# A change to a kernel

A Trainium2 kernel in raw Bass. Each change is traced through the code before it is run; then its result is given, and at the end why.

## The inputs

From the reference program:

~~~python
D_MODEL = 1024
BATCH = 1
SEQ = 256
DEPTH = 1
HEAD_DIM = 64
DIL_GROUPS = ((128, 1), (512, 4), (2048, 16))
N_DIL_GROUPS = 3
A_HEADS_PER_GROUP = 4
A_HEADS = N_DIL_GROUPS * A_HEADS_PER_GROUP
A_WIDTH = A_HEADS * HEAD_DIM
A_OUT = A_HEADS_PER_GROUP * HEAD_DIM
SB_HEADS = 8
SB_WIDTH = SB_HEADS * HEAD_DIM
BLOCK = 128
ROPE_THETA = 10000.0
MEM_LEN = 256
X_HEADS = 4
X_HEAD_DIM = 128
X_WIDTH = X_HEADS * X_HEAD_DIM
D_FF = ((8 * D_MODEL // 3 + 127) // 128) * 128
CONV_WIDTH = 3
EPS = 1e-6
IN_COLS = 3 * A_WIDTH + 3 * SB_WIDTH + 2 * D_MODEL
DEPTH_2 = 2
CHUNK = 64
D_POOL = D_MODEL // 4
POOL_WINDOWS = (2, 4, 8, 16)
N_POOL_GROUPS = len(POOL_WINDOWS)
POOL_GROUP = D_POOL // N_POOL_GROUPS
D_GMLP = 3 * D_MODEL // 8
GMLP_HEADS = 4
GMLP_HEAD_DIM = D_GMLP // GMLP_HEADS
GMLP_BLOCK = 128
D_CONV = D_MODEL - D_POOL - D_GMLP
CONV_WIDTH_2 = 31
D_MIX = D_POOL + D_GMLP + D_CONV
D_IN = D_POOL + 2 * D_GMLP + 2 * D_CONV
D_FF_2 = 2816
N_EXPERTS = 8
TOP_K = 2
def setup_inputs(seed=0):
    out = dict(first_inputs(seed))
    for name, value in second_inputs(seed + 1).items():
        if name != "x":
            out[name + "_2"] = value
    return out
def setup_inputs(seed=0):
    import zlib
    import numpy as np
    out = dict(_drawn_inputs(seed))
    spreads = {}
    factors = {'b_gate': 8.0,
     'ln_x_g': 4.219,
     'ln_mem_g': 7.967,
     'ln_ffn_g': 6.452,
     'conv_b': 8.0,
     'gm_norm_g_2': 3.542,
     'conv_ln_b_2': 3.648,
     'conv_pw_b_2': 2.989}
    for name, (base, spread) in spreads.items():
        noise = np.random.default_rng([zlib.crc32(name.encode()), seed]).standard_normal(out[name].shape)
        drawn = base * np.exp(spread * noise) if base else spread * noise
        out[name] = __import__('jax').numpy.asarray(drawn.astype(out[name].dtype))
    for name, factor in factors.items():
        out[name] = (out[name] * factor).astype(out[name].dtype)
    return out
~~~

## The kernel

This version passes the check below. Parts that the changes do not touch are left out, as marked.

~~~python
from collections import namedtuple
from contextlib import ExitStack
import numpy as np
import concourse.bass as bass
from concourse import mybir
F = mybir.dt.float32
FR = mybir.dt.float32r
I32 = mybir.dt.int32
ALU = mybir.AluOpType
ACT = mybir.ActivationFunctionType
AX = mybir.AxisListType.X
CAP = 128
SMALL = 64
# ... lines 14 to 28 left out
CCOL = {}
# ... lines 30 to 34 left out
def shape_constants(cap):
# ... lines 36 to 51 left out
        for b, (tb, sb) in enumerate(((0, 0), (1, 0), (1, 1))):
# ... lines 53 to 68 left out
    c["iota"] = np.tile(np.where(p < cap, p, -5000)[None, :], (128, 1))
# ... lines 70 to 72 left out
    c["eidx"] = np.tile(e[None, :] * 1.0, (128, 1))
    return np.concatenate([np.asarray(c[n], np.float32).reshape(128, k) for n, k in CONSTS], axis=1)
EVENTS = (
# ... lines 76 to 82 left out
    "sg sig mixp mix_sum mix_hi mix_lo xadd sq l_turn l_hi l_lo "
    "q xs xs_max xs_exp xs_p xt xt_ev xav "
# ... lines 85 to 91 stand in the diff
GROUPS = {"qk": 2, "va": 2, "va2": 2, "qkb": 2, "vb": 2, "xk": 2, "xv": 2, "ga": 2, "gb": 2, "bra": 8, "brb": 4,
          "wo": 4, "xq": 2, "xo": 4, "ug": 2, "uv": 2, "ud": 4, "mc": 2, "mv": 2, "mu": 2, "ma": 2, "mo0": 4,
# ... lines 94 to 97 left out
    def wait_ge(self, sem, value):
        if self.passed.get(sem.name, 0) < value:
            self.passed[sem.name] = value
            self.e.wait_ge(sem, value)
# ... lines 102 to 105 left out
        self.order, self.at = list(order), 0
    def take(self):
        b = self.order[self.at % len(self.order)]
        self.at += 1
        return b
# ... lines 111 to 121 left out
def program(nc, x, mem, consts, w, out, cap):
    ctx = ExitStack()
    with ctx:
        S = Events(*[ctx.enter_context(nc.semaphore(f"s_{n}")) for n in EVENTS])
        def at(name, shape, off, dt=F):
# ... lines 127 to 143 left out
        X = at("X", [128, 2, 1024], b0)
# ... lines 145 to 204 left out
        py = at("py", [128, 2, 256], ph + 59 * KB)
# ... lines 206 to 216 left out
        rr = at("rr", [128, 512], ph + 15 * KB)
        flag = at("flag", [128, 16], ph + 17 * KB, I32)
        lgT = at("lgT", [128, 256], ph + 12 * KB)
        Pm = at("Pm", [128, 2, 256], ph + 18 * KB, FR)
# ... lines 221 to 223 left out
        yH = at("yH", [128, 1024], ph + 30 * KB, FR)
        yL = at("yL", [128, 1024], ph + 34 * KB, FR)
        sg = [at(f"sg{i}", [128, 512], ph + 38 * KB + 4 * KB * i) for i in range(2)]
        hh = [at(f"hh{i}", [128, 512], ph + 40 * KB + 4 * KB * i) for i in range(2)]
        iota, before, tie, eidx = c2[:, 0:128], c2[:, 128:256], c2[:, 256:320], c2[:, 320:328]
        tie4 = tie.rearrange("p (e j) -> p e j", e=8)
# ... lines 230 to 232 left out
        gate = rr[:, 16:32].rearrange("p (t e) -> p t e", t=2)
        sel = rr[:, 32:48].rearrange("p (t e) -> p t e", t=2)
        pos = rr[:, 48:64].rearrange("p (t e) -> p t e", t=2)
        num, m1, z1 = rr[:, 64:72], rr[:, 72:74], rr[:, 74:76]
        A4 = rr[:, 128:256].rearrange("p (t e j) -> p t e j", t=2, e=8)
        B4 = rr[:, 256:384].rearrange("p (t e j) -> p t e j", t=2, e=8)
        rank, capv, ids = rr[:, 400:407], rr[:, 408:416], rr[:, 416:423]
        hot7 = rr[:, 424:473].rearrange("p (j e) -> p j e", j=7)
        posn = rr[:, 474:488].rearrange("p (t j) -> p t j", t=2)
        gaten = rr[:, 488:502].rearrange("p (t j) -> p t j", t=2)
# ... lines 243 to 248 left out
        PmS = at("PmS", [128, 2, 256], ph + 6 * KB, FR)
# ... lines 250 to 308 left out
            if l == 0:
                add_ffn(w["ffn_wg_2"][0], w["ffn_wu_2"][0], 0, w["ffn_wd_2"][0])
# ... lines 311 to 318 stand in the diff
                    j, i = chunks[c]
                    for name in ("moe_wg_2", "moe_wu_2"):
# ... lines 321 to 349 left out
        def prod(n, g=-1):
            return group_end[n][g]
# ... lines 352 to 382 left out
        def depth(n):
            return 3 if first_wide - 3 <= n < first_moe else 2
        pairs = [[0], [1, 2], [3, 4]]
        ends = [order.index((j, 6)) for j in range(8)]
# ... lines 387 to 400 stand in the diff
            return first_moe + idx + 6 * c + (4 if c < 55 else 0)
# ... lines 402 to 408 stand in the diff
            def slab(c, idx):
                if idx < 4:
                    return main_end + idx + (6 * c - 2 if c else 0)
# ... lines 412 to 424 stand in the diff
        its = [(j, tb) for j in range(4) for tb in range(2)]
        XS = 128.0 ** -0.5
# ... lines 427 to 440 left out
        def tensor(e):
# ... lines 442 to 444 left out
            def claim(b, *by):
                for sem, value in emptied[b]:
                    t.wait_ge(sem, value)
                emptied[b] = by
                return banks[b]
# ... lines 450 to 564 left out
            def attention_a():
                for i in range(len(its) + 2):
# ... lines 567 to 589 left out
                    if i >= 2:
# ... lines 591 to 595 left out
                        pairs = [(g, sb) for g in range(3) for sb in range(tb + 1)]
# ... lines 597 to 928 left out
            def routing():
# ... lines 930 to 940 left out
                mm.then_inc(S.logit, 1)
                b = bank["lg"] = ring.take()
                t.wait_ge(S.route_a, 2)
# ... lines 944 to 946 left out
                mm.then_inc(S.logit, 1)
                b = bank["rank"] = ring.take()
                t.wait_ge(S.route, 2)
                t.wait_ge(S.in_rt, 32)
                o = claim(b, (S.route, 3))
                e.matmul(o[:, 0:8], before, sel[:, 0, :], start=True, stop=True)
                e.matmul(o[:, 8:16], before, sel[:, 1, :], start=True, stop=False)
                e.matmul(o[:, 8:16], ones, sel[:, 0, :], start=False, stop=True).then_inc(S.logit, 1)
                bank["num"] = 0
                o = claim(0, (S.route, 6))
                e.matmul(o[:, 0:8], ones, sel[:, 0, :], start=True, stop=False)
                e.matmul(o[:, 0:8], ones, sel[:, 1, :], start=False, stop=True).then_inc(S.logit, 1)
            def mixture():
# ... lines 960 to 966 stand in the diff
                            o_ = 256 * jj + 128 * tb
# ... lines 968 to 974 stand in the diff
                        for q in range(3):
                            mm = e.transpose(o[:, 128 * q:128 * q + 128],
                                             PmS[:, tb, 64 * q:64 * q + 128].bitcast(F), ident)
                        mm.then_inc(S.pick_turn, 1)
# ... lines 979 to 1003 stand in the diff
                    o_ = 256 * max(j - 1, 0) % 512 + 128 * tb
                    return Pt[((j + 1) // 2) % 2][:, o_:o_ + 128]
                def scatter(j, tb, half):
                    b = bank["out", j, tb, half] = ring.take()
                    if j < 5:
                        t.wait_ge(S.ye_lo, 2 * j + 2)
                        t.wait_ge(S.pt, (j + 1) // 2 + 1)
                        o = claim(b, (S.moe_add, back_no[j, tb, half]))
                        e.matmul(o[:, :], placed(j, tb), yH[:, 512 * half:512 * half + 512], start=True, stop=False)
                        e.matmul(o[:, :], placed(j, tb), yL[:, 512 * half:512 * half + 512], start=False,
                                 stop=True).then_inc(S.scat, 1)
# ... lines 1015 to 1021 stand in the diff
                def turn_hidden(q):
                    j = order[q][0]
# ... lines 1024 to 1029 left out
                def rows_by(n, o, j, s):
                    if j < 5:
                        H, Lo = pieces(n)
                        t.wait_ge(S.lo, cut(n))
                        t.wait_ge(S.xg_hi, eviction((j + 1) // 2, 2 * s + 1, max(j - 1, 0) % 2))
                        t.wait_ge(S.xg_lo, eviction((j + 1) // 2, 2 * s + 1, max(j - 1, 0) % 2))
# ... lines 1036 to 1086 left out
                for c in range(len(order) + 1):
                    if c < len(order):
                        j, i = order[c]
                        for which in range(2):
                            b = bank["gu", c, which] = ring.take()
                            o = claim(b, (S.h if which else S.silu, c + 1))
                            for s in range(2):
# ... lines 1094 to 1103 stand in the diff
                            if i == 2:
                                turn_picks(p)
# ... lines 1106 to 1108 left out
                        if c == 7:
                            t.wait_ge(S.flag, 2)
                            flags["pe"] = e.value_load(flag[0:1, 0:1], min_val=0, max_val=1)
                    if c > 0:
                        for s in range(2):
                            down_by(slab_of(c - 1, 4 + s), c - 1, s)
                            for j, tb, half in back.get((c, s), ()):
# ... lines 1116 to 1133 stand in the diff
                    b = bank["pick again", p] = misc.take()
                    t.wait_ge(S.pick, B.picks(p))
                    o = claim(b, (S.pt, B.pair0 + p + 1))
                    for j in B.pairs[p]:
                        for tb in range(2):
                            o_ = 256 * (j % 2) + 128 * tb
                            mm = e.transpose(o[:, o_:o_ + 128],
                                             Pm[:, tb, 128 * (j % 2):128 * (j % 2) + 128].bitcast(F), ident)
                    mm.then_inc(S.pick_turn, 1)
                def collect(p, n, low):
                    b = bank["xg again", p, n, low] = misc.take()
                    src = tokL if low else tokH
                    width = 128 * len(B.pairs[p])
                    t.wait_ge(S.lrow if low else S.trh, 2 * (n // 2) + 2)
# ... lines 1148 to 1153 left out
                    mm.then_inc(S.gath_lo if low else S.gath_hi, 1)
                def placed(j, tb):
                    o_ = 256 * (j % 2) + 128 * tb
                    return Pt[(B.pair0 + j // 2) % 2][:, o_:o_ + 128]
                def scatter(j, tb, half):
                    b = bank["out again", j, tb, half] = misc.take()
                    t.wait_ge(S.ye_lo, B.y0 + 2 * j + 2)
                    t.wait_ge(S.pt, B.pair0 + j // 2 + 1)
                    o = claim(b, (S.moe_add, B.add0 + 4 * j + 2 * tb + half + 1))
                    e.matmul(o[:, :], placed(j, tb), yH[:, 512 * half:512 * half + 512], start=True, stop=False)
                    e.matmul(o[:, :], placed(j, tb), yL[:, 512 * half:512 * half + 512], start=False,
                             stop=True).then_inc(S.scat, 1)
# ... lines 1166 to 1177 left out
                for c in range(len(B.chunks) + 1):
# ... lines 1179 to 1203 left out
                    if c > 0:
                        q = c - 1
                        j, i = B.chunks[q]
                        for s in range(2):
                            n = B.slab(q, 4 + s)
                            H, Lo = pieces(n)
                            order = [(k, half) for k in range(2) for half in range(2)]
                            if (i, s) == (6, 1):
                                order = [(k, half) for half in range(2) for k in range(2)]
# ... lines 1213 to 1262 left out
        def scalar(e):
            a = Port(e)
            steps, done = [0], [1]
            def step(ins):
                steps[0] += 1
                ins.then_inc(S.act_step, 1)
                return steps[0]
# ... lines 1270 to 1288 left out
            def take(n):
                hi_to(n + depth(n))
# ... lines 1291 to 1518 left out
            def ffn(f):
# ... lines 1520 to 1555 left out
                for i in range(12):
                    G, V = fb[i % 2], fb[2 + i % 2]
                    if i == 3:
                        if f == 0:
                            a.wait_ge(S.xadd, 8)
                            row_load(grow[:, :], w["ln_f_g"], 1024, S.in_grow)
                            c0, width = CCOL["band"]
                            load(band[:, :, :].rearrange("p g t -> p (g t)"), consts[:, c0:c0 + width], S.in_band)
                            layer_loads(0)
                        else:
# ... lines 1566 to 1571 left out
                            c0 = CCOL["iota"][0]
# ... lines 1573 to 1693 left out
            def mixture():
# ... lines 1695 to 1713 left out
                def evict_few(n):
                    a.wait_ge(S.gath_s, n + 1)
                    copy(xgS[:, 2 * n:2 * n + 2, :], banks[bank["xg few", n]][:, :]
                         .rearrange("p (c s) -> p c s", c=2)[:, :, 0:192]).then_inc(S.xgs, 1)
# ... lines 1718 to 1729 left out
                for c in range(len(order) + 1):
                    held = []
                    if c < len(order):
                        j, i = order[c]
                        width = 512 if j < 5 else 256
# ... lines 1735 to 1740 left out
                        a.wait_ge(S.prod, prod(slab_of(c, 1)))
                        if c > 1:
# ... lines 1743 to 1752 stand in the diff
                            if i == 2:
                                turn_picks(p)
                            if 2 <= i <= 5:
                                held.append((p, i - 2))
                        if c == 7:
                            a.wait_ge(S.flag, 2)
                            flags["act"] = e.value_load(flag[0:1, 0:1], min_val=0, max_val=1)
                    if c > 0:
                        j, i = order[c - 1]
# ... lines 1762 to 1768 left out
                        if i == 6 and j < 5:
                            for half in range(2):
                                a.wait_ge(S.prod, prod(n, half))
                                if j > 0:
                                    a.wait_ge(S.scat, back_no[j - 1, 1, 1])
                                copy(yH[:, 512 * half:512 * half + 512], banks[half][:, :]).then_inc(S.ye_hi, 1)
# ... lines 1775 to 1878 left out
        def vector(e):
            v = Port(e)
            steps, roots, done = [0], [0], [1]
            def step(ins):
                steps[0] += 1
                ins.then_inc(S.step, 1)
                return steps[0]
# ... lines 1886 to 1901 left out
            def take(n):
                lo_to(n + depth(n))
# ... lines 1904 to 1908 left out
            def newton(slot, t):
# ... lines 1910 to 1914 left out
                for turn in range(3):
# ... lines 1916 to 1918 left out
                    for tb, (y, d, u) in enumerate(cols):
                        v.wait_ge(S.step, t[tb])
                        ins = e.scalar_tensor_tensor(y, u, 1.5, y, ALU.add, ALU.mult)
# ... lines 1922 to 1926 left out
            def mean_squares(slot, width, eps, sem, first, second):
                t = []
                for tb in range(2):
                    c0 = stat(3, slot, tb)
                    v.wait_ge(sem, first[tb])
                    t.append(step(e.tensor_scalar(c0, c0, -0.5 / width, -0.5 * eps, ALU.mult, ALU.add)))
                for tb in range(2):
                    c0, c1_, d = (stat(q, slot, tb) for q in (3, 4, 5))
# ... lines 1935 to 2191 left out
            def ffn(f):
# ... lines 2193 to 2204 left out
                def opening():
# ... lines 2206 to 2210 left out
                    def back(q):
# ... lines 2212 to 2294 left out
            def mixers(l):
# ... lines 2296 to 2299 left out
                def taps():
                    at = {}
                    order = [(k, 1) for k in range(3)]
                    order += [(k - 3 * (u == 2), u) for k in range(3, 34) for u in (1, 2)]
                    for k, u in order:
                        if k < 31:
                            o, src = co[:, u, :], hc[:, u, 2 + k:258 + k]
                            wk = prm[:, dwc + u + 3 * k:dwc + u + 3 * k + 1]
                            if k == 0:
                                v.wait_ge(S.th, 3 * l + u)
                                ins = e.tensor_scalar(o, src, wk, pcol("conv_dw_b_2", 3 * l + u), ALU.mult, ALU.add)
                            else:
                                v.wait_ge(S.taps, at[u])
                                ins = e.scalar_tensor_tensor(o, src, wk, o, ALU.mult, ALU.add)
# ... lines 2314 to 2411 left out
            def gm_squares(l):
                t = []
                for tb in range(2):
                    c0 = stat(3, 4, tb)
                    v.wait_ge(S.sq_gm, 4 * l + 2 * tb + 1)
                    t.append(step(e.tensor_scalar(c0, c0, -0.5 / 384, -0.5 * EPS, ALU.mult, ALU.add)))
                for tb in range(2):
                    c0, c1_, d = (stat(q, 4, tb) for q in (3, 4, 5))
# ... lines 2420 to 2427 left out
            def routing():
# ... lines 2429 to 2457 left out
                e.scalar_tensor_tensor(rr[:, 48:64], banks[bank["rank"]][:, 0:16], 1000.0, rr[:, 32:48], ALU.add,
                                       ALU.mult).then_inc(S.route, 1)
                v.wait_ge(S.route, 3)
                e.tensor_scalar(rr[:, 48:64], rr[:, 48:64], -1000.0, None, ALU.add).then_inc(S.route, 1)
            def token_low():
                for half, o in enumerate((slice(0, 512), slice(512, 1024))):
                    for tb in range(2):
                        v.wait_ge(S.trh, 2 * half + tb + 1)
                        e.scalar_tensor_tensor(tokL[:, tb, o], scr[:, tb, o], sm[:, tb:tb + 1],
                                               tokH[:, tb, o].bitcast(F), ALU.mult, ALU.subtract).then_inc(S.lrow, 1)
            def gates():
# ... lines 2469 to 2472 left out
                e.tensor_reduce(m1, L, AX, ALU.max, negate=True).then_inc(S.route, 1)
                v.wait_ge(S.route_a, 4)
                s = step(e.tensor_tensor(gate, gate, sel, ALU.mult))
                v.wait_ge(S.step, s)
                s = step(e.tensor_reduce(z1, gate, AX, ALU.add))
# ... lines 2478 to 2480 left out
                for tb in range(2):
                    e.tensor_scalar(gate[:, tb, :], gate[:, tb, :], z1[:, tb:tb + 1], None, ALU.mult)\
                        .then_inc(S.gate, 1)
# ... lines 2484 to 2543 stand in the diff
                    v.wait_ge(S.logit, 1)
                    for jj, j in enumerate(pairs[p]):
# ... lines 2546 to 2548 left out
                        e.tensor_copy(xgL[j % 3][:, 2 * n:2 * n + 2, :], src[:, :, 128 * jj:128 * jj + 128])\
                            .then_inc(S.xg_lo, 1)
                def add_block(j, tb, half):
                    xs = X[:, tb, 512 * half:512 * half + 512]
                    g = gaten[:, tb, j - 1:j] if j else gate[:, tb, 0:1]
                    e.scalar_tensor_tensor(xs, banks[bank["out", j, tb, half]][:, :], g, xs, ALU.mult,
                                           ALU.add).then_inc(S.moe_add, 1)
                def turned_hidden(q):
                    if order[q][0] < 5:
                        v.wait_ge(S.ht_hi, q + 1)
                        e.tensor_tensor(hTL[q % 2][:, :], banks[bank["h", q]][:, :], hTH[q % 2][:, :].bitcast(F),
                                        ALU.subtract).then_inc(S.ht_lo, 1)
                v.wait_ge(S.route, 4)
                v.wait_ge(S.in_rt, 32)
                pick(0)
# ... lines 2564 to 2567 left out
                for c in range(len(order) + 1):
                    held = []
                    if c < len(order):
                        j, i = order[c]
# ... lines 2572 to 2580 stand in the diff
                            lo_to(min(slab_of(c, s) + 2, main_end - 1))
                        v.wait_ge(S.silu, c + 1)
                        v.wait_ge(S.prod, prod(slab_of(c, 3)))
                        if c > 1:
                            v.wait_ge(S.h_turn, c - 1)
                        e.tensor_tensor(hh[c % 2][:, 0:width], sg[c % 2][:, 0:width],
                                        banks[bank["gu", c, 1]][:, 0:width], ALU.mult).then_inc(S.h, 1)
                        if j in (0, 2):
                            p = j // 2 + 1
                            if i == 1:
                                pick(p)
                            if 2 <= i <= 5:
                                held.append((p, i - 2))
                        if c == 7:
                            v.wait_ge(S.flag, 2)
                            flags["dve"] = e.value_load(flag[0:1, 0:1], min_val=0, max_val=1)
                    if c > 0:
                        j, i = order[c - 1]
                        n = slab_of(c - 1, 5)
                        for s in range(2):
# ... lines 2601 to 2603 left out
                            for j_, tb, half in back.get((c, s), ()):
                                v.wait_ge(S.scat, back_no[j_, tb, half])
                                add_block(j_, tb, half)
                            if s == 0 and c == len(order) - 1:
                                turned_hidden(c)
                        if i == 6 and j < 5:
                            for half in range(2):
                                o = slice(512 * half, 512 * half + 512)
                                v.wait_ge(S.ye_hi, 2 * j + half + 1)
# ... lines 2613 to 2620 stand in the diff
                        v.wait_ge(S.gath_lo, 4 * (B.pair0 + p))
                    for j in B.pairs[p]:
                        for tb in range(2):
                            e.tensor_scalar(Pm[:, tb, 128 * (j % 2):128 * (j % 2) + 128], iota, posj[:, j, tb:tb + 1], None,
                                            ALU.is_equal).then_inc(S.pick, 1)
                def evict(p, n):
                    v.wait_ge(S.gath_lo, 4 * (B.pair0 + p) + n + 1)
                    v.wait_ge(S.logit, 1)
                    for j in B.pairs[p]:
# ... lines 2630 to 2632 left out
                        e.tensor_copy(xgL[j % 3][:, 2 * n:2 * n + 2, :],
                                      src[:, :, 128 * (j % 2):128 * (j % 2) + 128]).then_inc(S.xg_lo, 1)
                def add_block(j, tb, half):
                    xs = X[:, tb, 512 * half:512 * half + 512]
                    v.wait_ge(S.gate, 2)
                    e.scalar_tensor_tensor(xs, banks[bank["out again", j, tb, half]][:, :], gatej[:, j, tb:tb + 1], xs, ALU.mult,
                                           ALU.add).then_inc(S.moe_add, 1)
                def turned_hidden(q):
                    v.wait_ge(S.ht_hi, B.c0 + q + 1)
                    e.tensor_tensor(hTL[q % 2][:, :], banks[bank["h again", q]][:, :], hTH[q % 2][:, :].bitcast(F),
                                    ALU.subtract).then_inc(S.ht_lo, 1)
# ... lines 2644 to 2646 left out
                for c in range(len(B.chunks) + 1):
# ... lines 2648 to 2668 left out
                    if c > 0:
# ... lines 2670 to 2681 left out
                        if i == 6:
                            for half in range(2):
                                o = slice(512 * half, 512 * half + 512)
                                v.wait_ge(S.ye_hi, B.y0 + 2 * j + half + 1)
                                split_cols(S.ye_lo, yL[:, o], yH[:, o], banks[half][:, :])
                j = B.jobs - 1
                for half in range(2):
                    for tb in range(2):
                        v.wait_ge(S.scat, B.scat0 + 4 * j + half + 1)
                        add_block(j, tb, half)
            def finish(k, added, Zo):
                v.wait_ge(S.in_grow, 48)
                for tb in range(2):
                    v.wait_ge(S.moe_add, added + tb + 1)
# ... lines 2696 to 2698 left out
                for tb in range(2):
                    v.wait_ge(S.root, roots[0] - 1 + tb)
                    v.wait_ge(S.moe_add, added + 2 + tb + 1)
                    e.scalar_tensor_tensor(Zo[:, tb, 512:1024], X[:, tb, 512:1024], stat(0, 6, tb), grow[:, 512:1024],
                                           ALU.mult, ALU.mult).then_inc(S.fin_v, 1)
            def overflow_jobs():
                ov, pre, hot, some = rr[:, 80:88], rr[:, 88:96], rr[:, 96:120], rr[:, 120:123]
# ... lines 2706 to 2712 stand in the diff
                s = step(e.tensor_tensor(tmp, ov.unsqueeze(1).broadcast_to([128, 8, 8]), tie4, ALU.mult))
                v.wait_ge(S.step, s)
                s = step(e.tensor_reduce(pre, tmp, AX, ALU.add))
                for j in range(3):
                    v.wait_ge(S.step, s)
                    s = step(e.scalar_tensor_tensor(hot3[:, j, :], pre, float(j), ov, ALU.is_equal, ALU.mult))
                    v.wait_ge(S.step, s)
                    step(e.tensor_reduce(some[:, j:j + 1], hot3[:, j, :], AX, ALU.add))
                    s = step(e.tensor_tensor(tmp[:, 0, :], hot3[:, j, :], eidx, ALU.mult))
# ... lines 2722 to 2724 left out
                    e.tensor_copy(flag[:, 8 + j:9 + j], rr[:, 77:78]).then_inc(S.flag, 1)
# ... lines 2726 to 2756 left out
            with e.If(flags["dve"] > 0):
                v = Port(e, v.passed)
                overflow_jobs()
                experts(Again)
# ... lines 2761 to 2766 stand in the diff
            e.memset(hc[:, :, 0:32], 0.0).then_inc(S.zero, 1)
            for l in range(2):
# ... lines 2769 to 2771 left out
                    e.tensor_scalar(diag[:, k, :], ident, prm[:, dwc + 3 * k:dwc + 3 * k + 1], None, ALU.mult)\
                        .then_inc(S.dwdiag, 1)
# ... lines 2774 to 2779 stand in the diff
                e.dma_start(dst, src).then_inc(sem, 16)
            def send(n):
                _, src, kc, cols = plan[n]
                dst = raws[home[n]][:, 0:kc * cols].rearrange("p (c n) -> p c n", n=cols)
                if earlier[n] in few_slabs:
                    s.wait_ge(S.prod, prod(earlier[n]))
                elif earlier[n] is not None:
# ... lines 2787 to 2798 left out
            for n in range(5):
                if n == 2:
                    c0 = CCOL["rot"][0]
# ... lines 2802 to 2807 left out
            c0 = CCOL["maskA"][0]
# ... lines 2809 to 2841 left out
        for name, k in PARAMS[2:]:
# ... lines 2843 to 2845 left out
            done = 0
# ... lines 2847 to 2886 left out
~~~

## The check

Each version is built for the chip and then run in the instruction-level simulator with its race detector on. The run must end, and the outputs must be finite and agree with the reference within bounds. A version can fail by a data race, a semaphore race, a deadlock, NaN or inf, wrong values, a read of memory that it has not written, or a refusal by the build. The simulator fills memory that was never written with NaN and refuses most reads of bytes that still belong to an earlier tile. The race detector takes semaphore waits and drains, with what follows from them, as order. Queue order serves between TensorE's matmuls and transposes, except in the row-tile case below; on another engine it does not order a compute instruction's write after an earlier compute instruction's read, whatever the distance. It also counts as data races, when nothing orders them, two engines on one PSUM bank and 32-partition quadrant, reads included; two matmuls from different row tiles of one tiling mode into one bank and quadrant; and two Pool instructions in which different Q7 cores both read or both write the same 16 partitions, the cores being counted from each operand's start partition. A wait on an engine's compute instruction covers its earlier compute instructions. Most reads of SBUF or PSUM bytes last written under another tensor's name are refused, padding included.

## Change 1, to the kernel above

~~~diff
--- before.py
+++ after.py
@@ -85,7 +85,7 @@
     "ur_v ur_a up_g cv_a cv cv_g yf h_hi h_lo us gx sq_g xres "
     "glu_s glu_a glu_t th taps mrow sq_gm vn ws_turn ws pool py gm yg dw co0 cat_mm cat_hi cat_lo "
     "cln_mm dd csq cln_v cln_diag "
-    "route_a rt_lo logit txg route trh pick lrow pick_turn pt gath_hi gath_lo xg_hi xg_lo "
+    "route_a rt_lo logit txg route trh pick pick_few order blank lrow pick_turn pt gath_hi gath_lo xg_hi xg_lo "
     "gate flag pts gath_s xgs ys silu h h_turn ht_hi ht_lo ye_hi ye_lo scat moe_add fin_sq fin_g fin_a fin_v"
 ).split()
 Events = namedtuple("Events", EVENTS)
@@ -311,8 +311,14 @@
         first_moe = len(plan)
         first_wide = 15
         assert (first_moe, (first_wide - first_moe) % 4) == (128, 3)
-        order = [(j, i) for j in (0, 1, 2, 3, 5, 6, 7, 4) for i in range(7)]
-        assert order[-1] == (4, 6) and len(order) == 56
+        order = [(0, 0), (0, 1)]
+        left = {False: [(j, i) for j in range(5) for i in range(7)][2:],
+                True: [(j, i) for j in range(5, 8) for i in range(7)]}
+        while left[False]:
+            few = (21 - len(left[True])) * 33 <= (33 - len(left[False])) * 19 and len(left[True]) > 2
+            order.append(left[few].pop(0))
+        order += left[True]
+        assert order[-2:] == [(7, 5), (7, 6)] and len(order) == 56
         def expert_slabs(chunks):
             for c in range(len(chunks) + 1):
                 if c < len(chunks):
@@ -387,14 +393,14 @@
         many = [sum(j < 5 for j, _ in order[:c]) for c in range(57)]
         back, back_no = {}, {}
         for j in sorted(range(8), key=lambda j: ends[j]):
-            if j != 4:
+            if j != 7:
                 for tb in range(2):
                     for half in range(2):
                         back.setdefault((ends[j] + 2 + tb, half if j < 5 else 0), []).append((j, tb, half))
         for key in sorted(back):
             for block in back[key]:
                 back_no[block] = len(back_no) + 1
-        assert max(back) <= (56, 1) and len(back_no) == 28
+        assert max(back) <= (56, 1) and len(back_no) == 28 and order[-1][0] == 7
         def slab_of(c, idx):
             if idx < 4:
                 return first_moe + idx + (6 * c - 2 if c else 0)
@@ -402,7 +408,7 @@
         def eviction(p, n, jj):
             return 4 * sum(len(q) for q in pairs[:p]) + n * len(pairs[p]) + jj + 1
         class Again:
-            jobs, c0, lo0, pair0, scat0, add0, y0 = 3, 56, 35, 3, 30, 32, 10
+            jobs, c0, lo0, pair0, scat0, add0, y0 = 3, 56, 35, 3, 32, 32, 10
             chunks = [(j, i) for j in range(3) for i in range(7)]
             pairs = [[0, 1], [2]]
             @staticmethod
@@ -412,13 +418,13 @@
                 return main_end + idx + 6 * c + (4 if c < 20 else 0)
             @staticmethod
             def picks(p):
-                return 18 + (4, 6)[p]
+                return 10 + (4, 6)[p]
             @staticmethod
             def taken_in(p, n, j):
                 return 20 + (2 * n + j + 1, 8 + n + 1)[p]
             @staticmethod
             def scattered(j):
-                return 30 + 4 * j + 4
+                return 32 + 4 * j + 4
         flags, bank = {}, {}
         later_params = []
         all8 = [(k, k) for k in range(8)]
@@ -960,7 +966,7 @@
                 ring = Ring(range(3, 8))
                 def turn_picks(p):
                     b = bank["pick", p] = ring.take()
-                    t.wait_ge(S.pick, (2, 14, 18)[p])
+                    t.wait_ge(S.pick, (2, 6, 10)[p])
                     o = claim(b, (S.pt, p + 1))
                     for jj in range(len(pairs[p])):
                         for tb in range(2):
@@ -968,7 +974,7 @@
                             mm = e.transpose(o[:, o_:o_ + 128], Pm[:, tb, 128 * jj:128 * jj + 128].bitcast(F), ident)
                     mm.then_inc(S.pick_turn, 1)
                 def turn_few_picks():
-                    t.wait_ge(S.pick, 10)
+                    t.wait_ge(S.pick_few, 8)
                     for tb in range(2):
                         b = bank["pick few", tb] = ring.take()
                         o = claim(b, (S.pts, tb + 1))
@@ -979,25 +985,26 @@
                 def collect(p, n, low):
                     b = bank["xg", p, n, low] = ring.take()
                     src = tokL if low else tokH
-                    width = 128 * len(pairs[p])
-                    t.wait_ge(S.pick, (2, 14, 18)[p])
+                    if p == 0:
+                        t.wait_ge(S.blank, 2)
+                    t.wait_ge(S.pick, (2, 6, 10)[p])
                     t.wait_ge(S.lrow if low else S.trh, 2 * (n // 2) + 2)
                     o = claim(b, (S.xg_lo if low else S.xg_hi, eviction(p, n, len(pairs[p]) - 1)))
                     for c in range(2):
                         for tb in range(2):
                             d = 128 * (2 * n + c)
-                            mm = e.matmul(o[:, 256 * c:256 * c + width], src[:, tb, d:d + 128], Pm[:, tb, 0:width],
+                            mm = e.matmul(o[:, 256 * c:256 * c + 256], src[:, tb, d:d + 128], Pm[:, tb, :],
                                           start=(tb == 0), stop=(tb == 1))
                     mm.then_inc(S.gath_lo if low else S.gath_hi, 1)
                 def collect_few(n):
                     b = bank["xg few", n] = ring.take()
-                    t.wait_ge(S.pick, 10)
+                    t.wait_ge(S.pick_few, 8)
                     o = claim(b, (S.xgs, n + 1))
                     for c in range(2):
                         d = 128 * (2 * n + c)
                         for q, src in enumerate((tokH, tokL)):
                             for tb in range(2):
-                                mm = e.matmul(o[:, 256 * c:256 * c + 192], src[:, tb, d:d + 128], PmS[:, tb, 0:192],
+                                mm = e.matmul(o[:, 256 * c:256 * c + 256], src[:, tb, d:d + 128], PmS[:, tb, :],
                                               start=(q, tb) == (0, 0), stop=(q, tb) == (1, 1))
                     mm.then_inc(S.gath_s, 1)
                 def placed(j, tb):
@@ -1015,7 +1022,7 @@
                     else:
                         t.wait_ge(S.ys, j - 4)
                         t.wait_ge(S.pts, 2)
-                        o = claim(b, (S.moe_add, back_no[j, tb, half]))
+                        o = claim(b, (S.moe_add, back_no[j, tb, half] if j < 7 else 28 + 2 * half + tb + 1))
                         q = 384 * tb + 128 * ((j - 5 + 2 * half) % 3)
                         e.matmul(o[:, :], PtS[64 * half:64 * half + 64, q:q + 128], ys[64 * half:64 * half + 64, :],
                                  start=True, stop=True).then_inc(S.scat, 1)
@@ -1094,10 +1101,10 @@
                                 rows_by(slab_of(c, 2 * which + s), o, j, s)
                             if which == 0 and c > 0:
                                 turn_hidden(c - 1)
-                        if c in (2, 3):
-                            collect_few(2 * c - 4)
-                            collect_few(2 * c - 3)
-                        if c == 6:
+                        if c < 2:
+                            collect_few(2 * c)
+                            collect_few(2 * c + 1)
+                        if c == 4:
                             turn_few_picks()
                         if j in (0, 2):
                             p = j // 2 + 1
@@ -1116,18 +1123,9 @@
                                 scatter(j, tb, half)
                             if s == 0 and c == len(order) - 1:
                                 turn_hidden(c)
-                for half in range(2):
-                    o = []
-                    for tb in range(2):
-                        b = bank["out", 4, tb, half] = ring.take()
-                        o.append(claim(b, (S.moe_add, 28 + 2 * half + tb + 1)))
-                    t.wait_ge(S.pt, 3)
-                    for y, done in ((yH, S.ye_hi), (yL, S.ye_lo)):
-                        t.wait_ge(done, 8 + half + 1)
-                        for tb in range(2):
-                            mm = e.matmul(o[tb][:, :], placed(4, tb), y[:, 512 * half:512 * half + 512],
-                                          start=y is yH, stop=y is yL)
-                    mm.then_inc(S.scat, 1)
+                for tb in range(2):
+                    for half in range(2):
+                        scatter(7, tb, half)
             def experts(B):
                 up, misc = Ring(range(4, 8)), Ring(range(2, 8))
                 def turn_picks(p):
@@ -1743,10 +1741,10 @@
                             a.wait_ge(S.h, c - 1)
                         e.activation(sg[c % 2][:, 0:width], banks[bank["gu", c, 0]][:, 0:width], ACT.Silu)\
                             .then_inc(S.silu, 1)
-                        if c in (2, 3):
-                            evict_few(2 * c - 4)
-                            evict_few(2 * c - 3)
-                        if c == 6:
+                        if c < 2:
+                            evict_few(2 * c)
+                            evict_few(2 * c + 1)
+                        if c == 4:
                             turn_few_picks()
                         if j in (0, 2):
                             p = j // 2 + 1
@@ -2484,60 +2482,16 @@
                 v.wait_ge(S.logit, 4)
                 e.tensor_copy(num, banks[bank["num"]][:, 0:8]).then_inc(S.route, 1)
                 v.wait_ge(S.route, 6)
-            def sort():
-                n7 = num[:, 1:8]
-                nj, ne = (n7.unsqueeze(d).broadcast_to([128, 7, 7]) for d in (1, 2))
-                A3 = rr[:, 128:177].rearrange("p (e j) -> p e j", e=7)
-                B3 = rr[:, 256:305].rearrange("p (e j) -> p e j", e=7)
-                C4 = rr[:, 128:226].rearrange("p (t j e) -> p t j e", t=2, j=7)
-                v.wait_ge(S.route, 6)
-                step(e.tensor_tensor(A3, nj, ne, ALU.is_gt))
-                s = step(e.tensor_tensor(B3, nj, ne, ALU.is_equal))
-                v.wait_ge(S.step, s)
-                s = step(e.tensor_tensor(B3, B3, tie4[:, 1:8, 1:8], ALU.mult))
-                v.wait_ge(S.step, s)
-                s = step(e.tensor_tensor(A3, A3, B3, ALU.add))
-                v.wait_ge(S.step, s)
-                s = step(e.tensor_reduce(rank, A3, AX, ALU.add))
-                v.wait_ge(S.step, s)
-                step(e.tensor_scalar(capv[:, 1:8], rank, 4.0, float(SMALL - cap), ALU.is_ge, ALU.mult))
-                s = step(e.tensor_tensor(hot7, rank.unsqueeze(1).broadcast_to([128, 7, 7]),
-                                         iota[:, 0:7].unsqueeze(2).broadcast_to([128, 7, 7]), ALU.is_equal))
-                v.wait_ge(S.step, s)
-                step(e.tensor_scalar(capv[:, 0:1], num[:, 0:1], 0.0, float(cap), ALU.mult, ALU.add))
-                step(e.tensor_scalar(capv[:, 1:8], capv[:, 1:8], float(cap), None, ALU.add))
-                s = step(e.tensor_tensor(A3, hot7, eidx[:, 1:8].unsqueeze(1).broadcast_to([128, 7, 7]), ALU.mult))
-                v.wait_ge(S.step, s)
-                s = step(e.tensor_reduce(ids, A3, AX, ALU.add))
-                v.wait_ge(S.step, s)
-                e.tensor_copy(flag[:, 1:8], ids).then_inc(S.flag, 1)
-                hot = hot7.unsqueeze(1).broadcast_to([128, 2, 7, 7])
-                for src, dst in ((pos, posn), (gate, gaten)):
-                    v.wait_ge(S.gate, 2)
-                    s = step(e.tensor_tensor(C4, hot, src[:, :, 1:8].unsqueeze(2).broadcast_to([128, 2, 7, 7]),
-                                             ALU.mult))
-                    v.wait_ge(S.step, s)
-                    s = step(e.tensor_reduce(dst, C4, AX, ALU.add))
-                    v.wait_ge(S.step, s)
-                s = step(e.tensor_tensor(rr[:, 80:88], num, capv, ALU.is_gt))
-                v.wait_ge(S.step, s)
-                s = step(e.tensor_reduce(rr[:, 76:77], rr[:, 80:88], AX, ALU.max))
-                v.wait_ge(S.step, s)
-                e.tensor_copy(flag[:, 0:1], rr[:, 76:77]).then_inc(S.flag, 1)
             def mixture():
                 def place(j, tb):
                     return posn[:, tb, j - 1:j] if j else pos[:, tb, 0:1]
                 def pick(p):
                     if p > 0:
                         v.wait_ge(S.gath_lo, 4 * p)
+                        v.wait_ge(S.flag, 2)
                     for jj, j in enumerate(pairs[p]):
                         for tb in range(2):
                             e.tensor_scalar(Pm[:, tb, 128 * jj:128 * jj + 128], iota, place(j, tb), None,
-                                            ALU.is_equal).then_inc(S.pick, 1)
-                def pick_few():
-                    for q, j in enumerate((5, 6, 7, 5)):
-                        for tb in range(2):
-                            e.tensor_scalar(PmS[:, tb, 64 * q:64 * q + 64], iota[:, 0:SMALL], place(j, tb), None,
                                             ALU.is_equal).then_inc(S.pick, 1)
                 def evict(p, n):
                     v.wait_ge(S.gath_lo, 4 * p + n + 1)
@@ -2572,9 +2526,6 @@
                         width = 512 if j < 5 else 256
                         for s in range(2):
                             lo_to(min(slab_of(c, s) + 2, main_end - 1))
-                        if c == 1:
-                            sort()
-                            pick_few()
                         if c > 0:
                             turned_hidden(c - 1)
                         for s in range(2, 4):
@@ -2613,8 +2564,9 @@
                                 split_cols(S.ye_lo, yL[:, o], yH[:, o], banks[half][:, :])
                 for half in range(2):
                     for tb in range(2):
-                        v.wait_ge(S.scat, 29 + half)
-                        add_block(4, tb, half)
+                        v.wait_ge(S.scat, 28 + 2 * tb + half + 1)
+                        v.wait_ge(S.moe_add, 28)
+                        add_block(7, tb, half)
             def experts(B):
                 def pick(p):
                     if p > 0:
@@ -2706,7 +2658,7 @@
                 hot3 = hot.rearrange("p (j e) -> p j e", j=3)
                 tmp = rr[:, 256:320].rearrange("p (a b) -> p a b", a=8)
                 tmp2 = rr[:, 320:336].rearrange("p (t e) -> p t e", t=2)
-                v.wait_ge(S.scat, 30)
+                v.wait_ge(S.scat, 32)
                 v.wait_ge(S.moe_add, 32)
                 v.wait_ge(S.fin_a, 2)
                 v.wait_ge(S.fin_v, 2)
@@ -2761,6 +2713,83 @@
                 finish(1, 40, Z2)
         def gpsimd(e):
             g = Port(e)
+            steps = [0]
+            def step(ins):
+                steps[0] += 1
+                ins.then_inc(S.order, 1)
+                return steps[0]
+            def sort():
+                n7 = num[:, 1:8]
+                def summed(dst, src, o):
+                    shape = src.shape[1:-1]
+                    n = int(np.prod(shape))
+                    t = rr[:, o:o + 3 * n].rearrange("p (e j) -> p e j", j=3)
+                    if len(shape) == 2:
+                        t = rr[:, o:o + 3 * n].rearrange("p (t e j) -> p t e j", e=7, j=3)
+                    col = [(slice(None),) * (len(shape) + 1) + (slice(k, k + 1),) for k in range(7)]
+                    low, high = ((slice(None),) * (len(shape) + 1) + (slice(k, k + 3),) for k in (0, 3))
+                    s = step(e.tensor_tensor(t, src[low], src[high], ALU.add))
+                    g.wait_ge(S.order, s)
+                    s = step(e.tensor_tensor(t[col[0]], t[col[0]], t[col[1]], ALU.add))
+                    step(e.tensor_tensor(t[col[2]], t[col[2]], src[col[6]], ALU.add))
+                    g.wait_ge(S.order, s + 1)
+                    return step(e.tensor_tensor(dst, t[col[0]], t[col[2]], ALU.add))
+                nj, ne = (n7.unsqueeze(d).broadcast_to([128, 7, 7]) for d in (1, 2))
+                A3 = rr[:, 128:177].rearrange("p (e j) -> p e j", e=7)
+                B3 = rr[:, 256:305].rearrange("p (e j) -> p e j", e=7)
+                C3 = rr[:, 320:369].rearrange("p (e j) -> p e j", e=7)
+                C4 = rr[:, 128:226].rearrange("p (t j e) -> p t j e", t=2, j=7)
+                g.wait_ge(S.route, 6)
+                s = step(e.tensor_tensor(C3, nj, ne, ALU.subtract))
+                g.wait_ge(S.order, s)
+                step(e.tensor_scalar(A3, C3, 0.0, None, ALU.is_gt))
+                s = step(e.tensor_scalar(B3, C3, 0.0, None, ALU.is_equal))
+                g.wait_ge(S.order, s)
+                s = step(e.tensor_tensor(B3, B3, tie4[:, 1:8, 1:8], ALU.mult))
+                g.wait_ge(S.order, s)
+                s = step(e.tensor_tensor(A3, A3, B3, ALU.add))
+                g.wait_ge(S.order, s)
+                s = summed(rank.unsqueeze(2), A3, 184)
+                g.wait_ge(S.order, s)
+                step(e.tensor_scalar(capv[:, 1:8], rank, 4.0, float(SMALL - cap), ALU.is_ge, ALU.mult))
+                s = step(e.tensor_tensor(C3, rank.unsqueeze(1).broadcast_to([128, 7, 7]),
+                                         iota[:, 0:7].unsqueeze(2).broadcast_to([128, 7, 7]), ALU.subtract))
+                g.wait_ge(S.order, s)
+                s = step(e.tensor_scalar(hot7, C3, 0.0, None, ALU.is_equal))
+                g.wait_ge(S.order, s)
+                step(e.tensor_scalar(capv[:, 0:1], num[:, 0:1], 0.0, float(cap), ALU.mult, ALU.add))
+                step(e.tensor_scalar(capv[:, 1:8], capv[:, 1:8], float(cap), None, ALU.add))
+                s = step(e.tensor_tensor(A3, hot7, eidx[:, 1:8].unsqueeze(1).broadcast_to([128, 7, 7]), ALU.mult))
+                g.wait_ge(S.order, s)
+                s = summed(ids.unsqueeze(2), A3, 184)
+                g.wait_ge(S.order, s)
+                e.tensor_copy(flag[:, 1:8], ids).then_inc(S.flag, 1)
+                hot = hot7.unsqueeze(1).broadcast_to([128, 2, 7, 7])
+                for src, dst in ((pos, posn), (gate, gaten)):
+                    g.wait_ge(S.gate, 2)
+                    s = step(e.tensor_tensor(C4, hot, src[:, :, 1:8].unsqueeze(2).broadcast_to([128, 2, 7, 7]),
+                                             ALU.mult))
+                    g.wait_ge(S.order, s)
+                    s = summed(dst.unsqueeze(3), C4, 232)
+                    g.wait_ge(S.order, s)
+                s = step(e.tensor_tensor(rr[:, 80:88], num, capv, ALU.subtract))
+                g.wait_ge(S.order, s)
+                s = step(e.tensor_scalar(rr[:, 80:88], rr[:, 80:88], 0.0, None, ALU.is_gt))
+                g.wait_ge(S.order, s)
+                s = summed(rr[:, 76:77].unsqueeze(1), rr[:, 80:87].unsqueeze(1), 184)
+                g.wait_ge(S.order, s)
+                s = step(e.tensor_tensor(rr[:, 76:77], rr[:, 76:77], rr[:, 87:88], ALU.add))
+                g.wait_ge(S.order, s)
+                s = step(e.tensor_scalar(rr[:, 76:77], rr[:, 76:77], 0.0, None, ALU.is_gt))
+                g.wait_ge(S.order, s)
+                e.tensor_copy(flag[:, 0:1], rr[:, 76:77]).then_inc(S.flag, 1)
+            def place(j, tb):
+                return posn[:, tb, j - 1:j] if j else pos[:, tb, 0:1]
+            def pick_few():
+                for q, j in enumerate((5, 6, 7, 5)):
+                    for tb in range(2):
+                        e.tensor_scalar(PmS[:, tb, 64 * q:64 * q + 64], iota[:, 0:SMALL], place(j, tb), None,
+                                        ALU.is_equal).then_inc(S.pick_few, 1)
             e.memset(stage[:, :, :], 0.0).then_inc(S.zero, 1)
             e.memset(sm[:, 250:252], 0.0).then_inc(S.zero, 1)
             g.wait_ge(S.xadd, 8)
@@ -2774,6 +2803,12 @@
                 g.wait_ge(S.ws_turn, l + 1)
                 g.wait_ge(S.dwdiag, 32 * l + 31)
                 e.memset(wsT[64:128, :, 0:64], 0.0).then_inc(S.dwdiag, 1)
+            g.wait_ge(S.prod, prod(first_moe - 1))
+            for tb in range(2):
+                e.tensor_scalar(Pm[:, tb, 128:256], iota, -1.0, None, ALU.is_equal).then_inc(S.blank, 1)
+            sort()
+            g.wait_ge(S.lrow, 4)
+            pick_few()
         def sync(e):
             s = Port(e)
             def load(dst, src, sem):
~~~

### Trace

1. The diff in order.
 - EVENTS gains `pick_few`, `order`, `blank`.
 - The `order` list interleaves few-row jobs 5 to 7 with wide jobs 0 to 4. Job 7 now ends last.
 - `back` and `back_no` exclude job 7 instead of job 4.
 - `Again` uses `scat0` 32 and `picks` base 10.
 - Tensor: pick thresholds become 2/6/10, `collect` and `collect_few` read 256 columns, `collect_few` runs at c 0 and 1, and the tail is four `scatter(7, ...)`.
 - Scalar: `evict_few` moves to c 0 and 1, `turn_few_picks` to c 4.
 - Vector: `sort` and `pick_few` go, `pick` gains `S.flag` 2, the tail adds job 7, and the overflow wait becomes `S.scat` 32.
 - Pool: gains the blanking of `Pm[:, tb, 128:256]`, `sort`, and `pick_few`.

2. Is the list of 56 well formed? With a few-row and b wide chunks taken after (0,0) and (0,1), a few-row one is taken when 33a <= 19b and more than two remain. Trip 1: 0 <= 0 gives (5,0) at index 2. Then 33 <= 0 is false, so (0,2) is at index 3. At b = 32, 33*18 = 594 <= 608 takes the nineteenth few-row chunk, then the last wide one. Total 2+33+19+2 = 56, ending in (7,5) and (7,6). Both assertions hold.

3. Ends and returns. Wide ends fall at indices 9, 20, 31, 42, 53. Few-row ends are 19, 38, 55. Job 4 returns at (55,0), (55,1), (56,0), (56,1), so the maximum is (56,1). Seven jobs times four blocks give 28. The assertion holds.

4. Can two adds to one `X` block now lie too close on VectorE? Job 5 tb 0 adds at c = 21 and job 1 tb 0 at (22,0). The latter's scatter waits `S.ye_lo` 4, whose second increment of job 1 is issued at the end of c = 21, after job 5's tb 0 adds. `S.scat` carries this to VectorE, so the pair is ordered. Job 5 tb 1 at (22,0) and job 1 tb 1 at (23,0) have chunk 23's waits between them: (23) is wide, and its products need `lo` cuts issued at the top of c = 23. The cut details are left out.

5. The tail. Tensor emits tb outer and half inner: scat 29, 30, 31, 32. Vector waits `28 + 2 * tb + half + 1`, hence 29, 31, 30, 32 in its half-outer order. Bank claims use `28 + 2 * half + tb + 1`, which matches that add order. `S.moe_add` 28 covers all previous adds to X. `Again` starts at scat 32, consistent with 28 + 4.

6. Pick counts. Vector now emits 2, then 4, then 4 picks: 2, 6, 10. The eight few-row increments moved to `S.pick_few`. `Again.picks` gives 14 and 16, which agrees. For two semaphores with one producer each, no increment can substitute for another.

7. Is there a cycle? At c = 0 Tensor waits `S.pick_few` 8. Pool needs `route` 6, `gate` 2, `lrow` 4 and `prod(first_moe - 1)`, all earlier than the chunk loop by the names printed; the calling order is partly left out. `collect(0, ...)` waits `S.blank` 2, which Pool issues before `sort`, needing only `prod(127)`. Vector's `pick(1)` at c = 1 waits `S.flag` 2, given by Pool's `sort`. No printed edge returns.

8. Pool operands in `sort`. All lie in SBUF and start at partition 0, so each core stays on its partitions. The Trainium skill's GPSIMD page forbids PSUM there; none is used, since `num` is an SBUF copy. `summed` for 49 values uses 21 columns at 184:205, clear of A3 at 128:177. For C4 at 128:226 it uses 42 columns at 232:274. The final case has source shape [128,1,7] and 3 columns at 184. Seven addends are 0:3 + 3:6, then col0+col1 and col2+col6, then their sum: all seven are counted.

9. Order inside `sort`. C3 is read by A3 and B3, and the wait on B3 covers A3. C3's rewrite follows later waits. The `capv` writes precede later waited steps. `C4` for `gate` overwrites after the first `summed` result was waited. These close. `Pm` reads of 256 columns for p = 0 are covered by `S.blank` 2, and `pick(1)` overwrites them only after `gath_lo` 4. `PmS` is filled at q 0 to 3, all 256 columns.

10. What does the blanking read? `e.tensor_scalar(Pm[:, tb, 128:256], iota, -1.0, None, ALU.is_equal)` reads `iota`, which is `c2[:, 0:128]`. Its bytes come by DMA from `consts` in the scalar `ffn` branch at `c0 = CCOL["iota"][0]`, and the consumers' semaphore is `S.in_rt` with value 32. Tensor waits it before using `before`, and Vector before `pick(0)`.

11. Pool's printed waits before that instruction are `S.xadd` 8, `ws_turn`, `dwdiag`, and `S.prod, prod(first_moe - 1)`. None is `S.in_rt`. The product of slab 127 is mixer work that precedes `routing()`, where the printed Tensor wait for `in_rt` stands. The DMA page of the Trainium skill says only the full increment shows that the data landed, and issuing it early is not completion. `sort` itself is safe, since `route` 6 follows the rank matmul that waited `in_rt`; the blanking stands in front of that wait.

12. Could an omitted line order it? Another engine would have to wait `in_rt` and feed slab 127's product. The router weights' low split (`rt_lo`) is left out and could be such a place, though its name stands among the routing events. No printed line gives the edge.

13. Weighing. Order, counts, bank claims, tail and Pool arithmetic agree. The riskiest new access is Pool's `iota` read under `S.prod` alone against the DMA write of `c2`. The values would probably have landed in time, so the expected first report is a data race rather than bad numbers. The forecast is a data race, with the left-out `rt_lo` lines as the main way it could be closed.

Verdict before the run: it fails with a data race (chance of passing: 46 in 100).

### Result

The version passed the check. It also gave the right result on a Trainium2 chip.

## Why change 1 passed

A near version failed with a data race:

~~~text
RaceCondition: Single-core race (core 0)
READ(X_66) without proper synchronization with prior op WRITE(X_66) which is DVE instruction #1432, but this READ is only synchronized with DVE instructions through #1431.
[cut]
~~~

From that version to this one:

~~~diff
--- before.py
+++ after.py
@@ -2566,4 +2566,5 @@
                     for tb in range(2):
                         v.wait_ge(S.scat, 28 + 2 * tb + half + 1)
+                        v.wait_ge(S.moe_add, 28)
                         add_block(7, tb, half)
             def experts(B):
~~~

The closest break is the tail. Job 4 now ends at index 53, so its blocks return at (55,0), (55,1), (56,0) and (56,1), as adds 25 to 28. With nothing of `turned_hidden` between them (order index 55 is job 7), VectorE goes straight on to job 7's adds, which read and rewrite the same `X` blocks. The waits `S.scat` 29, 31, 30, 32 show that job 7's matmuls ended. They carry only the VectorE adds that TensorE had itself waited for through its bank claims.

The near version had only those waits, and its message says a read of `X_66` was ordered with DVE instructions through #1431, not with the writer #1432. That writer is likely one of job 4's last adds, 27 or 28; the message does not name the pair. `v.wait_ge(S.moe_add, 28)` waits for all 28 earlier adds and closes either case. The rule comes from the message, the check's text above and the Trainium skill's VectorE page: on VectorE a same-engine read after write needs a wait that covers the write, or an explicit drain. In the kernel before the change, job 7 ended at index 48 and returned at (50,0) and (51,0), with several chunks of waits before job 4's tail.

The trace in hindsight. The forecast was wrong. Steps 11 and 13 went wrong, on `e.tensor_scalar(Pm[:, tb, 128:256], iota, -1.0, ...)`; what steps 10 and 12 say of it stands. They took the lack of a printed path from `S.in_rt` to `prod(first_moe - 1)` for a missing edge. Step 12 itself said that lines which could hold it are left out, and step 11 inferred from the printed place of the `routing()` waits that nothing earlier waited. The detector, which passed this version, found that read ordered; the edge is not printed.

Step 4 compared only job 5 with job 1. The pair to compare was job 4 with job 7, which step 3's own ends, 53 and 55, put side by side. Step 5 rightly said that `S.moe_add` 28 covers all previous adds, but did not say that the `S.scat` waits alone do not, so the line that carries the tail was not weighed in step 13. The printed `back` keys and the tail loop show this. The recounted ends, pick thresholds and scatter numbers stand. The passing version does not have the fault named.

To carry over. When a reordering puts two read-modify-write adds to one buffer next to each other on VectorE, check for a wait that covers the earlier add, such as one on its own semaphore, or an explicit drain; the matmul's semaphore covers only the adds that TensorE's waits had covered. An edge that may lie in left-out lines is not shown to be missing.
